# A change to a kernel

A Trainium2 kernel in Tile. Each change is traced through the code before it is run; then its result is given, and at the end why.

## The inputs

From the reference program:

~~~python
D_MODEL = 1024
BATCH = 1
SEQ = 256
DEPTH = 2
N_MIXERS = 2
N_ML_LAYERS = (DEPTH + 1) // 2
N_NSA_LAYERS = DEPTH // 2
RMS_EPS = 1e-6
LN_EPS = 1e-6
NEG_INF = -1e30
ML_INNER = 2 * D_MODEL
ML_HEADS = 4
ML_DH = ML_INNER // ML_HEADS
ML_CONV = 4
ML_QKV_BLK = 4
ML_NBLK = ML_INNER // ML_QKV_BLK
ML_CHUNK = 64
NSA_HEADS = 16
NSA_GROUPS = 4
NSA_HPG = NSA_HEADS // NSA_GROUPS
NSA_DK = 64
NSA_DV = 64
NSA_INNER = NSA_HEADS * NSA_DV
NSA_PROJ = NSA_HEADS * NSA_DK + 6 * NSA_GROUPS * NSA_DK + NSA_INNER + 3 * NSA_HEADS
ROPE_DIM = NSA_DK // 4
ROPE_THETA = 500000.0
CMP_BLOCK = 32
CMP_STRIDE = 16
CMP_HIDDEN = 2 * NSA_DK
SEL_BLOCK = 64
SEL_TOPK = 16
SEL_LOCAL = 2
SEL_FORCE = 1e9
SEL_Q_BLOCK = 16
WINDOW = 512
WIN_Q_BLOCK = 128
kernel_name = 'mlstm_nsa_interleaved_hybrid'
_drawn_inputs = setup_inputs
def setup_inputs(seed: int = 0) -> dict:
    key = jax.random.key(seed)
    ks = jax.random.split(key, 24)
    f32 = jnp.float32
    def nrm(k, shape, fan):
        return jax.random.normal(k, shape, f32) * fan ** -0.5
    def gain(k, shape):
        return 1.0 + 0.02 * jax.random.normal(k, shape, f32)
    def small(k, shape, s=0.02):
        return s * jax.random.normal(k, shape, f32)
    LM, LN = N_ML_LAYERS, N_NSA_LAYERS
    b_if = jnp.concatenate([small(ks[10], (LM, ML_HEADS), 0.1),
                            jnp.linspace(3.0, 6.0, ML_HEADS, dtype=f32)[None, :]
                            + small(ks[11], (LM, ML_HEADS), 0.01)], axis=-1)
    return {
        'x': jax.random.normal(ks[0], (BATCH, SEQ, D_MODEL), f32),
        'ml_norm': gain(ks[1], (LM, D_MODEL)),
        'ml_w_in': nrm(ks[2], (LM, D_MODEL, 2 * ML_INNER), D_MODEL),
        'ml_conv_w': nrm(ks[3], (LM, ML_CONV, ML_INNER), ML_CONV),
        'ml_conv_b': small(ks[4], (LM, ML_INNER)),
        'ml_w_q': nrm(ks[5], (LM, ML_NBLK, ML_QKV_BLK, ML_QKV_BLK), ML_QKV_BLK),
        'ml_w_k': nrm(ks[6], (LM, ML_NBLK, ML_QKV_BLK, ML_QKV_BLK), ML_QKV_BLK),
        'ml_w_v': nrm(ks[7], (LM, ML_NBLK, ML_QKV_BLK, ML_QKV_BLK), ML_QKV_BLK),
        'ml_w_if': nrm(ks[8], (LM, 3 * ML_INNER, 2 * ML_HEADS), 3 * ML_INNER),
        'ml_b_if': b_if,
        'ml_ln_w': gain(ks[12], (LM, ML_INNER)),
        'ml_skip': gain(ks[13], (LM, ML_INNER)),
        'ml_w_out': nrm(ks[14], (LM, ML_INNER, D_MODEL), ML_INNER),
        'nsa_norm': gain(ks[15], (LN, D_MODEL)),
        'nsa_w_in': nrm(ks[16], (LN, D_MODEL, NSA_PROJ), D_MODEL),
        'nsa_b_gate': small(ks[17], (LN, 3 * NSA_HEADS)),
        'nsa_cmp_pe': small(ks[18], (LN, 2, CMP_BLOCK, NSA_DK), 0.1),
        'nsa_cmp_w1': nrm(ks[19], (LN, 2, CMP_BLOCK * NSA_DK, CMP_HIDDEN), CMP_BLOCK * NSA_DK),
        'nsa_cmp_w2': nrm(ks[20], (LN, 2, CMP_HIDDEN, NSA_DK), CMP_HIDDEN),
        'nsa_w_out': nrm(ks[21], (LN, NSA_INNER, D_MODEL), NSA_INNER),
        'final_norm': gain(ks[22], (D_MODEL,)),
    }
def setup_inputs(seed=0):
    import zlib
    import numpy as np
    out = dict(_drawn_inputs(seed))
    spreads = {}
    factors = {'ml_conv_b': 3.558,
     'ml_ln_w': 5.882,
     'ml_skip': 8.0,
     'nsa_norm': 8.0,
     'nsa_b_gate': 22.888,
     'nsa_cmp_pe': 4.072,
     'final_norm': 8.0}
    for name, (base, spread) in spreads.items():
        noise = np.random.default_rng([zlib.crc32(name.encode()), seed]).standard_normal(out[name].shape)
        drawn = base * np.exp(spread * noise) if base else spread * noise
        out[name] = __import__('jax').numpy.asarray(drawn.astype(out[name].dtype))
    for name, factor in factors.items():
        out[name] = (out[name] * factor).astype(out[name].dtype)
    return out
~~~

## The kernel

This version passes the check below. Parts that the changes do not touch are left out, as marked.

~~~python
from contextlib import ExitStack
import numpy as np
import concourse.bass as bass
import concourse.tile as tile
from concourse import mybir
from concourse._compat import with_exitstack
F32 = mybir.dt.float32
F32R = mybir.dt.float32r
AF = mybir.ActivationFunctionType
OP = mybir.AluOpType
AX = mybir.AxisListType
PSUM = bass.MemoryType.PSUM
P = 128
S = 256
D = 1024
KT = D // P
NH = 4
DH = 512
H2 = 16
G = 4
NEG = -1e30
F4 = 8
M2 = 5
VA = 2
SC = 7
YM = (1,)
LOOK = 2
PSB = {"ps": 2, "pt": 2, "px": 2, "acc0": 1, "acc1": 1}
WH = 5
WR = 4
PB = 5
PV = 4
ORDER = ("c", "k", "q0", "q1", "s2", "v", "g", "d0")
MORE = 4
CG = 1
GV = ((0, 0, 0),)
NSW = 1
LAG = (0, 4)
LAGS = {1: (0, 1)}
TR = ((0, 0),)
YH = ((3, 1),)
RBA = 3
TV = (('px', 'px'), ('acc0', 'acc1'))
TC = ('px', 'px')
TK = (('acc0', 'px'),) * 3
RE = (1, 0, 1)
KE = (0, 1)
QE = (1, 1)
ZF = 1
ZT = 3
WARM = 9
N0 = 1
SQA = (2, 3)
SQP = ()
EDGES = ((1, 8), (1, 32))
XTH = 2
NOT_POOL = (0, 1, 2, 11)
BOTH = (15, 16)
BY_DMA = [(i, 1) for i in list(range(18)) + list(range(24, 48, 2)) if i not in NOT_POOL] + [(i, 0) for i in BOTH]
WI1 = range(16)
STAGES = "A0 A1 B0 A2 B1 A3 B2 B3"
_C = {}
def _cols(table, items):
    o = 0
    for name, n in items:
        table[name] = (o, o + n)
        o += n
    return o
NC_C = _cols(_C, [
    ("bm", 32), ("maskt", P), ("mask2", 2 * P),
    ("ones", 2), ("cmask", 32), ("cany", 2), ("hmask", 4), ("oh", 512),
])
_A = {}
NC_A = _cols(_A, [
    ("wqk", 128), ("wv", 64), ("wkrep", 256), ("convw", 64), ("convb", 16), ("lnw", 16),
    ("skip", 16), ("bif", 2),
])
_B = {}
NC_B = _cols(_B, [("g", 8), ("pe", 32), ("w2k", P), ("w2v", 64), ("bg", 48)])
def constants():
    c = np.zeros((P, NC_C), np.float32)
    p = np.arange(P)
    def put(name, a):
        lo, hi = _C[name]
        c[:a.shape[0], lo:hi] = a.reshape(a.shape[0], hi - lo)
    put("bm", p[:, None] // 4 == np.arange(32)[None, :])
    oh = np.zeros((64, 4, P))
    for h in range(4):
        oh[h, h] = oh[32 + h, h] = 1.0
    put("oh", oh)
    put("maskt", np.where(p[:, None] > p[None, :], NEG, 0.0))
    m = np.where(p[None, :] > p[:, None], NEG, 0.0)
    put("mask2", np.concatenate([0.0 * m, m], 1))
    put("ones", np.ones((P, 2)))
    tok = lambda a: a.reshape(2, P, -1).transpose(1, 0, 2)
    cc = np.arange(16)
    ok = (cc[None, :] * 16 + 31 <= np.arange(S)[:, None]) & (cc[None, :] < 15)
    put("cmask", tok(np.where(ok, 0.0, NEG)))
    put("cany", tok(ok.any(1, keepdims=True).astype(np.float32)))
    put("hmask", (p // 64 * 2 + p // 16 % 2)[:, None] == np.arange(4)[None, :])
    return c
def rope_rows():
    pos = np.arange(S, dtype=np.float32)
    inv = np.float32(500000.0) ** (-np.arange(0, 16, 2, dtype=np.float32) / np.float32(16))
    ang = (pos[:, None] * inv[None, :].astype(np.float32)).T
    t = np.zeros((2, 64, 2, S), np.float32)
    t[:, :, 0] = 1.0
    t[:, 0:8, 0] = t[:, 8:16, 0] = np.cos(ang)
    t[:, 0:8, 1] = -np.sin(ang)
    t[:, 8:16, 1] = np.sin(ang)
    return t.reshape(P, 2 * S)
def prep(x, ml_norm, ml_w_in, ml_conv_w, ml_conv_b, ml_w_q, ml_w_k, ml_w_v, ml_w_if, ml_b_if,
         ml_ln_w, ml_skip, ml_w_out, nsa_norm, nsa_w_in, nsa_b_gate, nsa_cmp_pe, nsa_cmp_w1,
         nsa_cmp_w2, nsa_w_out, final_norm):
    o = {}
    f = np.float32
    o["x"] = x[0]
    o["xt"] = x[0].T.reshape(KT, P, S).transpose(1, 0, 2).reshape(P, KT * S)
    o["cst"] = constants()
    a = np.zeros((P, NC_A), f)
    def put(dst, tab, name, v):
        lo, hi = tab[name]
        dst[:v.shape[0], lo:hi] = v.reshape(v.shape[0], hi - lo)
    own = lambda w: w[0].reshape(16, 32, 4, 4).transpose(1, 3, 0, 2).reshape(P, 16, 4)
    put(a, _A, "wqk", np.concatenate([own(ml_w_q), own(ml_w_k)], 2))
    put(a, _A, "wv", own(ml_w_v))
    wk = ml_w_k[0].reshape(16, 32, 16).transpose(1, 0, 2)
    put(a, _A, "wkrep", np.repeat(wk[:, None], 4, 1).reshape(P, 256))
    chan = lambda v: v.reshape(-1, P).T
    put(a, _A, "convw", ml_conv_w[0].reshape(4, 16, P).transpose(2, 0, 1))
    put(a, _A, "convb", chan(ml_conv_b[0]))
    put(a, _A, "lnw", chan(ml_ln_w[0]))
    put(a, _A, "skip", chan(ml_skip[0]))
    o["pk0"] = np.concatenate([np.eye(P, dtype=f), chan(ml_norm[0])], 1)
    put(a, _A, "bif", ml_b_if[0].reshape(2, 4).T)
    o["pka"] = a
    wif = np.repeat(ml_w_if[0].reshape(3, 16, 32, 1, 4, 8), 4, 3).transpose(0, 2, 3, 1, 4, 5).reshape(3, P, 16, 4, 8)
    o["wvbd"] = np.zeros((32, 4, 16, 32, 4), f)
    o["wvbd"][np.arange(32), :, :, np.arange(32), :] = own(ml_w_v).reshape(32, 4, 16, 4)
    o["wvbd"] = o["wvbd"].reshape(P, 16, P)
    o["wif"] = np.concatenate([np.stack([wif[0], wif[1]], 2).reshape(P, 1024), wif[2].reshape(P, 512)], 1)
    o["wi1"] = ml_w_in[0].reshape(KT, P, 16, 256).transpose(2, 1, 0, 3).reshape(16 * P, 2048)
    o["wo1"] = ml_w_out[0].reshape(4, 4, P, 2, 512).transpose(3, 0, 2, 1, 4).reshape(8 * P, 2048)
    w = nsa_w_in[0]
    q, kc, vc, ks, vs, kw, vw, z, gl = np.split(w, np.cumsum([1024] + [256] * 6 + [1024]).tolist(), 1)
    def units(m):
        n = m.shape[1]
        return m.reshape(2, 4, P, n).transpose(0, 2, 1, 3).reshape(2 * P, 4 * n)
    cat = lambda *t: np.concatenate(t, 1)
    o["wi2"] = units(cat(kc, vc))
    keys = np.stack([ks.reshape(D, G, 64), kw.reshape(D, G, 64)], 2).reshape(D, 512)
    o["wi2k"] = cat(keys, q).reshape(KT, P, 6, 256).transpose(2, 1, 0, 3).reshape(6 * P, 2048)
# ... lines 153 to 157 left out
    b = np.zeros((P, NC_B), f)
    put(b, _B, "g", chan(nsa_norm[0]))
    put(b, _B, "pe", nsa_cmp_pe[0].reshape(2, 16, P).transpose(2, 0, 1))
    put(b, _B, "w2k", cat(nsa_cmp_w2[0, 0], nsa_cmp_w2[0, 0]))
    put(b, _B, "w2v", nsa_cmp_w2[0, 1])
    put(b, _B, "bg", np.repeat(nsa_b_gate[0][None], P, 0))
    o["pkb"] = b
    o["fng"] = np.repeat(final_norm[None], P, 0)
    return {k: np.ascontiguousarray(v) for k, v in o.items()}
@with_exitstack
def trunk(ctx, tc, a, out, dbg=None):
    nc = tc.nc
    dbg = dbg or {}
    sb = ctx.enter_context(tc.tile_pool(name="sb", bufs=1))
    layer = [ExitStack()]
    pool = [layer[0].enter_context(tc.tile_pool(name="s1", bufs=1))]
    pp = ctx.enter_context(tc.tile_pool(name="pp", bufs=1, space=PSUM))
    uid = [0]
    def tile_of(pl, shape, dt=F32, tag=None, bufs=1, name=None):
        uid[0] += 1
        n = f"{name or tag}_{uid[0]}"
        return pl.tile(shape, dt, tag=tag or n, bufs=bufs, name=n)
    def T(*x, **k):
        return tile_of(pool[0], *x, **k)
    def TS(*x, **k):
        return tile_of(sb, *x, **k)
    def PS(shape=(P, 512), tag="ps", name="ps"):
        uid[0] += 1
        return pp.tile(list(shape), F32, tag=tag, bufs=PSB[tag], name=f"{name}_{uid[0]}")
    f32 = lambda t: t.bitcast(F32)
    V, A, GP, PE = nc.vector, nc.scalar, nc.gpsimd, nc.tensor
    def behind(ins, first):
        tc.add_manual_dep(ins.ins, first.ins.name, mybir.DependencyInfo(mybir.DependencyClass.NoSync, mybir.DependencyReason.DATA), reason="order")
    def split(hi, lo, src):
        A.activation(hi, src, AF.Copy)
        V.tensor_tensor(lo, src, f32(hi), op=OP.subtract)
    pk0 = TS([P, P + KT], name="pk0")
    nc.scalar.dma_start(pk0, a["pk0"])
    xt = [TS([P, 2, 512], name="x") for _ in range(2)]
    xch0 = [T([P, 4, S], tag="zt", bufs=ZT, name="xch0") for _ in range(2)]
    def load_x(i):
        k = slice(2 * i % 4, 2 * i % 4 + 2)
        nc.sync.dma_start(xch0[i // 2][:, k, :].rearrange("p k s -> p (k s)"), a["xt"][:, i * 2 * S:(i + 1) * 2 * S])
    x_cols = lambda tb, kt: xt[kt // 4][:, tb, (kt % 4) * P:(kt % 4 + 1) * P]
    n_res = _C["oh"][0]
    cst = TS([P, n_res], name="cst")
    pka = T([P, NC_A], name="pka")
    pkb = TS([P, NC_B], name="pkb")
    C = lambda n: cst[:, _C[n][0]:_C[n][1]]
    CA = lambda n: pka[:, _A[n][0]:_A[n][1]]
    CB = lambda n: pkb[:, _B[n][0]:_B[n][1]]
    ident = pk0[:, 0:P]
    gain1 = pk0[:, P:]
    def load_unit(src, row, nk, nn):
        hk = nk // 2
        halves = []
        for i in range(2):
            raw = TS([P, hk, nn], tag="wr", bufs=WR)
            hi = TS([P, hk, nn], F32R, tag="wh", bufs=WH)
            lo = TS([P, hk, nn], F32R, tag="wl", bufs=WH)
            parts = 1 if loaded else 2
            for j in range(parts):
                if not loaded:
                    load_x(2 * i + j)
                w = hk // parts
                k = slice(j * w, (j + 1) * w)
                o = i * hk + j * w
                nc.sync.dma_start(raw[:, k, :].rearrange("p k n -> p (k n)"), src[row * P:(row + 1) * P, o * nn:(o + w) * nn])
                A.activation(hi[:, k, :], raw[:, k, :], AF.Copy)
                if (len(loaded), i) in BY_DMA:
                    A.activation(lo[:, k, :], raw[:, k, :], AF.Copy, scale=-1.0)
                    GP.dma_start(out=lo[:, k, :].rearrange("p k n -> p (k n)"), in_=raw[:, k, :].rearrange("p k n -> p (k n)"), accum_op=OP.add)
                else:
                    V.tensor_tensor(lo[:, k, :], raw[:, k, :], f32(hi[:, k, :]), op=OP.subtract)
            halves.append((hi, lo))
        return halves
    plan = [(a["wi1"], i, KT, 256) for i in WI1] + [(a["wo1"], i, 4, 512) for i in range(8)]
# ... lines 235 to 243 left out
    def ahead(n):
        while len(loaded) < min(n, len(plan)):
            loaded.append(load_unit(*plan[len(loaded)]))
    def next_unit(src, row_, nn):
        i = used[0]
        used[0] += 1
        assert plan[i][0] is src and plan[i][1] == row_ and plan[i][3] == nn, (i, row_, nn)
        ahead(i + 1 + LOOK)
        return loaded[i]
# ... lines 253 to 258 left out
    for _ in range(WARM):
        PE.matmul(idle, warm, warm, start=True, stop=True)
    mhalf = TS([P, 8], name="mhalf")
    GP.memset(mhalf, -0.5)
    def rstd_of(ms, n, name):
        k = ms.shape[1]
        me = T([P, k], name=name + "me")
        V.tensor_scalar(me, ms, 1.0 / n, 1e-6, op0=OP.mult, op1=OP.add)
        r = T([P, k], name=name)
        GP.tensor_tensor(r, me, mhalf[:, 0:k], op=OP.pow)
        return r
    ahead(N0)
    def transposed(kts, src, gain):
        pss = [PS((P, 2, S), tag=("ps", "pt")[kt // 2 % 2]) for kt in kts[::2]]
        at = lambda kt: pss[(kt - kts[0]) // 2][:, kt % 2, :]
        for tb in range(2):
            for kt in kts:
                PE.transpose(at(kt)[:, tb * P:(tb + 1) * P], src(tb, kt), ident)
        scaled(kts, at, gain)
    def scaled(kts, at, gain):
        for kt in kts:
            A.activation(hh[:, kt, :], at(kt), AF.Copy, scale=gain[:, kt:kt + 1])
            V.scalar_tensor_tensor(hl[:, kt, :], at(kt), gain[:, kt:kt + 1], f32(hh[:, kt, :]),
                                   op0=OP.mult, op1=OP.subtract)
    def new_h():
        return [TS([P, KT, S], F32R, tag="hT", bufs=2) for _ in range(2)]
# ... lines 285 to 293 left out
    def squares(ss, n, tb):
        junk = T([P, 512], tag="sq", bufs=1, name="junk")
        A.activation(junk, xt[n][:, tb, :], AF.Square, accum_out=ss[:, tb, n:n + 1])
    def token_scale(ss, name):
        ms = T([P, 2], name=name + "ms")
        V.tensor_reduce(ms, ss, axis=AX.X, op=OP.add)
        return rstd_of(ms, D, name)
# ... lines 301 to 303 left out
    def token_rows(r, bank, **place):
        dg = T([P, 2, P], name="dg", **place)
        ps = PS((P, S), tag=bank)
        for tb in range(2):
            V.tensor_scalar(dg[:, tb, :], ident, r[:, tb:tb + 1], None, op0=OP.mult)
            last[0] = PE.matmul(ps[:, tb * P:(tb + 1) * P], onesq, dg[:, tb, :], start=True, stop=True)
        return ps, dg
# ... lines 311 to 313 left out
    def norm1():
        V.tensor_tensor(sq1[:, 0, :], sq1[:, 0, :], sq1[:, 1, :], op=OP.add)
        ps = PS((P, 2, 2))
        for tb in range(2):
            sums = PE.matmul(ps[:, tb, :], sq1[:, 0, tb * P:(tb + 1) * P], onesq[:, 0:2], start=True, stop=True)
        V.tensor_copy(rb1, token_rows(rstd_of(ps[:, :, 0], D, "r1"), "ps")[0])
        held[EDGES[0]] = sums
        held[EDGES[1]] = last[0]
        A.activation(rb1h, rb1, AF.Copy, scale=0.5)
    norm1()
    ahead(2)
    nc.sync.dma_start(pka, a["pka"])
    spread = lambda r: r[:, None, :].to_broadcast([P, 2, S])
    bm = C("bm")[:, None, :, None].to_broadcast([P, 4, 32, 4])
    def blockdiag(src, after):
        t = T([P, 4, P], tag="m2", bufs=M2)
        ins = V.tensor_tensor(t.rearrange("p c (n j) -> p c n j", j=4),
                        src[:, :, None, :].to_broadcast([P, 4, 32, 4]), bm, op=OP.mult)
        behind(ins, after)
        return t
    def project_channels(src, row, evac, tag="px"):
        halves = next_unit(src, row, 256)
        ps = PS((P, 2, S), tag=tag)
        lags = LAGS.get(used[0] - 1, LAG)
        def product(k, c, i):
            hi, lo = halves[k // 4]
            w = (lo if i == 2 else hi)[:, k % 4, c * P:(c + 1) * P]
            m = PE.matmul(ps[:, c, :], w, (hl if i == 1 else hh)[:, k, :], start=(k, c, i) == (0, 0, 0),
                          stop=(k, i) == (KT - 1, 2), skip_group_check=True)
            if (used[0] - 1, done_[0]) in held:
                behind(m, held[used[0] - 1, done_[0]])
            done_[0] += 1
# ... lines 346 to 352 left out
    SG, PG = S + 8, P + 8
# ... lines 354 to 360 left out
    def heads_x(h):
# ... lines 362 to 364 left out
            def evac_x(ps, x_=xin[:, 2 * u:2 * u + 2, 3:]):
                scaled_x[h] = V.tensor_tensor(x_, ps, spread(rb1), op=OP.mult)
# ... lines 367 to 369 left out
        if h == XTH:
            V.tensor_copy(pkb[:, 0:1], xin[:, 0, 3:4])
            nc.sync.dma_start(pkb, a["pkb"])
            for i in range(2):
                V.tensor_copy(xt[i][:, 0, 0:1], xin[:, 0, 3:4])
                nc.sync.dma_start(xt[i], a["x"][:, i * 512:(i + 1) * 512].rearrange("(t p) c -> p t c", p=P))
    folded = {}
    def small_weights():
        bdvs = folded["bdv"] = T([P, 16, PG], name="bdv")
        wifs = [T([P, 16, n // 128, 8], tag="zt", bufs=ZT, name="wif") for n in (1024, 512)]
        V.tensor_copy(cst[:, 0:1], sq1[:, 0, 0:1])
        nc.sync.dma_start(cst, a["cst"][:, 0:n_res])
        for t, o_, n in list(zip(wifs, (0, 1024), (1024, 512)))[::-1]:
            V.tensor_copy(t[:, 0, 0, 0:1], sq1[:, 0, 0:1])
            nc.sync.dma_start(t.rearrange("p a b c -> p (a b c)"), a["wif"][:, o_:o_ + n])
        for c, dep in ((slice(0, 4), sq1[:, 0, 0:1]), (slice(4, 16), rb1[:, 0:1])):
            V.tensor_copy(bdvs[:, c.start, 0:1], dep)
            nc.sync.dma_start(bdvs[:, c, 0:P], a["wvbd"][:, c, :])
        folded["wif"] = wifs
    def fold():
# ... lines 390 to 395 left out
        AT = T([P, 16, 4], name="AT")
        V.tensor_reduce(AT, atmp.rearrange("p c i j -> p c j i"), axis=AX.X, op=OP.add)
        def gate_weights(out, wgt, wif, nq):
            tmp = T([P, 16, nq * 4, 8], tag="f4", bufs=F4, name="wtmp")
            V.tensor_tensor(tmp, wif, wgt[:, :, :, None].to_broadcast([P, 16, nq * 4, 8]), op=OP.mult)
            V.tensor_reduce(out, tmp.rearrange("p c i g -> p c g i"), axis=AX.X, op=OP.add)
# ... lines 402 to 404 left out
    def heads_products(h):
        if h == 0:
            fold()
        xin = xins.pop(h)
        own = slice(4 * h, 4 * h + 4)
        bdq = blockdiag(folded["AT"][:, own, :], scaled_x[h])
        bdv = folded["bdv"][:, own, :]
        xc = T([P, 4, S], tag="f4", bufs=F4, name="xc")
        tap_w = lambda tap, c: convw[:, tap, 4 * h + c:4 * h + c + 1]
        for c in range(4):
            cbias = CA("convb")[:, 4 * h + c:4 * h + c + 1]
            A.activation(xc[:, c, :], xin[:, c, 0:S], AF.Identity, scale=tap_w(0, c), bias=cbias)
        for c in range(4):
            for tap in range(1, 4):
# ... lines 419 to 424 left out
        q = T([P, 4, SG], tag="r4", bufs=8, name="q")
        GP.tensor_copy(q[:, :, S:SG], folded["gq"][:, own, :])
        for c2 in range(2):
            ps = PS((P, 2, S))
            for c in range(2):
                k = 2 * c2 + c
                PE.matmul(ps[:, c, :], bdq[:, k, :], xc[:, k, :], start=True, stop=True)
            A.activation(q[:, 2 * c2:2 * c2 + 2, 0:S], ps, AF.Copy)
        v = T([P, 2, 4, PG], tag="f4", bufs=F4, name="v")
        rest = PS((P, 2, PG), tag="acc0")
        for tb in range(2):
            ps = PS((P, 3, PG), tag="pt")
            for c in range(4):
                PE.matmul(ps[:, c, :] if c < 3 else rest[:, tb, :], xin[:, c, 3 + tb * P:3 + (tb + 1) * P],
                          bdv[:, c, :], start=True, stop=True)
            A.activation(v[:, tb, 0:3, :], ps, AF.Copy)
        A.activation(v[:, :, 3, :], rest, AF.Copy)
        V.tensor_tensor(gva, gva, v[:, :, :, P:PG], op=OP.add)
        ps = PS()
# ... lines 444 to 446 left out
        sc = T([P, 384], tag="sc", bufs=SC)
        A.activation(sc[:, 0:S], ps[:, 0:S], AF.Copy, scale=DH ** -0.5)
        A.activation(sc[:, S:384], ps[:, SG:SG + P], AF.Copy, scale=DH ** -0.5)
        V.tensor_tensor(gsc, gsc, ps[:, P:P + 2 * PG].rearrange("p (t n) -> p t n", t=2)[:, :, P:PG], op=OP.add)
        xcs.append(xc)
        vs1.append(v)
        scs.append(sc)
    def silu_z1(h):
        z = zt_[h] = T([P, 4, S], name="z")
        for u in range(2):
            def evac_z(ps, z=z[:, 2 * u:2 * u + 2, :]):
                V.tensor_tensor(z, ps, spread(rb1), op=OP.mult)
                A.activation(z, z, AF.Silu)
            project_channels(a["wi1"], 8 + 2 * h + u, evac_z)
    for stage in STAGES.split():
        {"A": heads_x, "B": heads_products, "Z": silu_z1}[stage[0]](int(stage[1]))
    ident_r = TS([P, P], F32R, name="ident_r")
# ... lines 464 to 468 left out
    def split_v(h):
        vsps.append([T([P, 2, DH], F32R, tag="r4", bufs=8, name="vsp") for _ in range(2)])
        hi, lo = (t.rearrange("p t (c n) -> p t c n", c=4) for t in vsps[h])
        src = vs1[h][:, :, :, 0:P]
        A.activation(hi, src, AF.Copy)
        V.tensor_tensor(lo, src, f32(hi), op=OP.subtract)
    for h in range(VA):
        split_v(h)
    gsum = T([P, 2, 8], name="gsum")
    V.tensor_reduce(gsum, gva.rearrange("p t c g -> p t g c"), axis=AX.X, op=OP.add)
    V.tensor_tensor(gsum, gsum, gsc, op=OP.add)
# ... lines 480 to 485 left out
    row = lambda i: rows[:, i, :]
# ... lines 487 to 497 left out
    GP.memset(half1, 0.5)
    A.activation(t1, t1, AF.Tanh, scale=0.5)
    A.activation(t1, t1, AF.Ln, scale=-0.5, bias=half1)
    mn = row(1)
    V.tensor_scalar(mn, fb, 0.0, None, op0=OP.min)
    V.tensor_tensor(mn, mn, t1, op=OP.add)
    Fc = row(2)
    V.tensor_tensor_scan(Fc, mn, zrow, 0.0, OP.add, OP.add)
    V.scalar_tensor_tensor(gm[0:NH, :], ip, bif[0:NH, 0:1], Fc, op0=OP.add, op1=OP.subtract)
    Mr = row(3)
    V.tensor_tensor_scan(Mr, gm[0:NH, :], zrow, 0.0, OP.max, OP.max)
    A.activation(negm[0:NH, 0:S], Mr, AF.Copy, scale=-1.0)
    V.scalar_tensor_tensor(negm[32:32 + NH, 0:S], Mr, -1.0, f32(negm[0:NH, 0:S]), op0=OP.mult, op1=OP.subtract)
    for i in (0, 32):
        A.activation(negm[i:i + NH, S:384], f32(negm[i:i + NH, P:S]), AF.Copy)
    m_ = row(0)
    V.tensor_tensor(m_, Fc, Mr, op=OP.add)
    A.activation(gm[32:32 + NH, :], m_, AF.Exp, scale=-1.0)
    gcol = T([P, 2, 64], name="gcol")
    ps = PS((P, 2, 64))
# ... lines 518 to 521 left out
    nc.scalar.dma_start(oh_.rearrange("p h m -> p (h m)"), a["cst"][0:64, n_res:])
    oh = T([64, 4, P], F32R, tag="m2", bufs=M2, name="oh")
    GP.tensor_copy(oh, oh_)
    hns = []
    for h in range(NH):
# ... lines 527 to 530 left out
        wb = wbd[:, 0:384]
        PE.matmul(wb, oh[:, h, :], negm, start=True, stop=False)
        PE.matmul(wbd.rearrange("p (a b) -> p a b", b=P)[:, 0:3:2, :], ident_r, maskt_r, start=False, stop=True)
        w = T([P, 384], tag="sc", bufs=SC)
        A.activation(w[:, 0:S], wb[:, 0:S], AF.Exp, bias=gcol[:, 0, h:h + 1])
        A.activation(w[:, S:384], wb[:, S:384], AF.Exp, bias=gcol[:, 1, h:h + 1])
        V.tensor_tensor(w, w, scs[h], op=OP.mult)
        ws = [T([P, 384], F32R, tag="sc", bufs=SC) for _ in range(2)]
        split(*ws, w)
        w2 = T([P, P], tag="w2", bufs=2, name="w2")
        V.tensor_tensor(w2, w[:, P:S], w[:, S:384], op=OP.add)
        den = wbd[:, 384:388].rearrange("p (t n) -> p t n", t=2)
        num = [PS(tag=t) for t in (("pt", "pt"), ("acc0", "acc1"))[h % 2]]
        for tb in range(2):
            blocks = ((0, 0),) if tb == 0 else ((0, P), (1, S))
            PE.matmul(den[:, tb, :], w2 if tb else w[:, 0:P], C("ones"), start=True, stop=True)
            three = [(jb, o, i, j) for jb, o in blocks for i, j in ((0, 0), (0, 1), (1, 0))]
            for t in three:
# ... lines 549 to 564 left out
        V.tensor_tensor(t, r, r, op=OP.mult)
# ... lines 566 to 569 left out
        GP.tensor_tensor(s, r, t, op=OP.mult)
        GP.tensor_tensor(nb, nb, t, op=OP.mult)
        hn = T([P, 2, DH], tag="f4", bufs=F4, name="hn")
        for tb in range(2):
            A.activation(hn[:, tb, :], num[tb], AF.Identity, scale=s[:, tb:tb + 1], bias=nb[:, tb:tb + 1])
        hns.append(hn)
        GP.tensor_tensor(xcs[h], xcs[h], CA("skip")[:, 4 * h:4 * h + 4, None].to_broadcast([P, 4, S]), op=OP.mult)
    lnw = CA("lnw")
    ys = []
    for h in range(NH):
        z = zt_[h] if h in zt_ else T([P, 4, S], tag="zt", bufs=ZT, name="z")
        for u in range(0 if h in zt_ else 2):
            def evac_z(ps, z=z[:, 2 * u:2 * u + 2, :]):
                V.tensor_tensor(z, ps, spread(rb1h), op=OP.mult)
                A.activation(ps, z, AF.Tanh)
                V.scalar_tensor_tensor(z, ps, 1.0, z, op0=OP.add, op1=OP.mult)
            project_channels(a["wi1"], 8 + 2 * h + u, evac_z)
        y = xcs[h]
        for c2 in range(2):
            ps = PS((P, 2, S))
            for c in range(2):
                for tb in range(2):
                    PE.transpose(ps[:, c, tb * P:(tb + 1) * P],
                                 hns[h][:, tb, (2 * c2 + c) * P:(2 * c2 + c + 1) * P], ident)
            for c in range(2):
                k = 2 * c2 + c
                V.scalar_tensor_tensor(y[:, k, :], ps[:, c, :], lnw[:, 4 * h + k:4 * h + k + 1], y[:, k, :],
                                       op0=OP.mult, op1=OP.add)
        (GP if h in YM else V).tensor_tensor(y, y, z, op=OP.mult)
        yh = T([P, 4, S], F32R, tag="r4", bufs=8)
        yl = T([P, 4, S], F32R, tag="r4", bufs=8)
        A.activation(yh, y, AF.Copy)
        V.tensor_tensor(yl, y, f32(yh), op=OP.subtract)
        ys.append((yh, yl))
    def out_project(src, nq, ys, each, order, tags, before=None, merged=False):
        accs, finish = {}, []
        for n, kq in order:
            if before:
                before(n, kq)
            if kq == 0:
                accs[n] = [[(slice(i * w, (i + 1) * w), PS((P, w), tag=t)) for i, t in enumerate(ts)]
                           for ts in tags[n] for w in (512 // len(ts),)]
            halves = next_unit(src, n * nq + kq, 512)
            yh, yl = ys[kq][:2]
            def block(tb, k, part, n=n, kq=kq, halves=halves, yh=yh, yl=yl, which=(0, 1, 2)):
                hi, lo = halves[k // 2]
                lh, ll = (t[:, k, tb * P:(tb + 1) * P] for t in (yh, yl))
                first, last = kq == 0 and k == 0, kq == nq - 1 and k == 3
                cols, acc = part
                three = [(lh, hi), (lh, lo), (ll, hi)]
                if last and (n, tb) not in TR:
                    three = three[::-1]
                for i, (l, r) in enumerate(three):
                    if i not in which:
                        continue
                    PE.matmul(acc, l, r[:, k % 2, cols], start=first and i == 0, stop=last and i == 2)
# ... lines 626 to 649 left out
    def after_block(n, tb, cols):
        squares(ss2, n, tb)
    gain2 = CB("g")
    def before_unit(n, kq):
        nonlocal hh, hl
        if (n, kq) == (1, 1):
            hh, hl = new_h()
            transposed(range(4), x_cols, gain2)
    out_project(a["wo1"], 4, ys, after_block, [(n, kq) for n in range(2) for kq in range(4)],
                [(("acc0",), ("acc1",))] * 2, before_unit)
    if "x1" in dbg:
        for tb in range(2):
            for n in range(2):
                nc.sync.dma_start(dbg["x1"][tb * P:(tb + 1) * P, n * 512:(n + 1) * 512], xt[n][:, tb, :])
        return
    layer[0].close()
    pool[0] = ctx.enter_context(tc.tile_pool(name="s2", bufs=1))
    transposed(range(4, 8), x_cols, gain2)
    r2 = token_scale(ss2, "r2")
    ps, dg = token_rows(r2, "acc0", tag="p0", bufs=PB)
# ... lines 670 to 672 left out
    if RBA & 1:
        A.activation(rb8, ps, AF.Copy, scale=0.125)
    else:
        V.tensor_scalar(rb8, ps, 0.125, None, op0=OP.mult)
    rbh = T([P, S], name="rbh")
    if RBA & 2:
        A.activation(rbh, ps, AF.Copy, scale=0.5)
    else:
        V.tensor_scalar(rbh, ps, 0.5, None, op0=OP.mult)
    rp = T([P, 2], name="rp")
    V.tensor_tensor(dg, rb.rearrange("p (s r) -> p r s", r=2), ident[:, None, :].to_broadcast([P, 2, P]), op=OP.mult)
    V.tensor_reduce(rp, dg, axis=AX.X, op=OP.add)
    def project_tokens(units, nn, tokens, evac, tags=("px", "px")):
        ps = [PS(tag=t) for t in tags]
        for i, (src, r_) in enumerate(units):
            halves = next_unit(src, r_, nn)
            for k0, low in ((0, False), (0, True), (2, False), (2, True)):
                for k in (k0, k0 + 1):
                    kt = 4 * i + k
                    hi, lo = halves[k // 2]
                    for t in range(2):
                        lh, ll = tokens(hh, kt, t), tokens(hl, kt, t)
                        o_ = ps[t][:, 0:nn]
                        if low:
                            PE.matmul(o_, lh, lo[:, k % 2, :], start=False, stop=kt == KT - 1)
                        else:
                            PE.matmul(o_, lh, hi[:, k % 2, :], start=kt == 0, stop=False)
                            PE.matmul(o_, ll, hi[:, k % 2, :], start=False, stop=False)
        for t in range(2):
            evac(t, ps[t][:, 0:nn])
    blocks = lambda h_, kt, t: h_[:, kt, t * P:(t + 1) * P]
    parity = lambda h_, kt, t: h_[:, kt, :].rearrange("p (s r) -> p r s", r=2)[:, t, :]
    trig = T([P, 2, S], name="trig")
    nc.scalar.dma_start(trig.rearrange("p a s -> p (a s)"), a["rope"])
    swaps = [T([P, 2, S], name="swap") for _ in range(NSW)]
    for t in swaps:
        GP.memset(t, 0.0)
    turn = lambda i: trig[:, i, None, :].to_broadcast([P, 2, S])
    def heads8(row, rbt, out, n, tags=("px", "px")):
        rot = T([P, 4, S], tag="khl", bufs=2, name="rot")
        for u in range(2):
            sw = swaps[(2 * n + u) % NSW]
            o_, r_ = (t[:, 2 * u:2 * u + 2, :] for t in (out, rot))
            project_channels(a["wi2k"], row + u, lambda ps: V.tensor_tensor(o_, ps, spread(rbt), op=OP.mult), tags[u])
            for r in range(2):
                for j in range(2):
                    to, fr = 64 * r + 8 * j, 64 * r + 8 - 8 * j
                    nc.sync.dma_start(sw[to:to + 8], o_[fr:fr + 8])
            (GP, V)[RE[0]].tensor_tensor(r_, o_, turn(0), op=OP.mult)
            (GP, V)[RE[1]].tensor_tensor(sw, sw, turn(1), op=OP.mult)
            (GP, V)[RE[2]].tensor_tensor(r_, r_, sw, op=OP.add)
        return rot
    half = lambda t, r: t[64 * r:64 * r + 64]
    ka, kb = (T([P, G, 2, S], F32R, name=n) for n in ("ka", "kb"))
    def keys():
        rot = heads8(0, rb, T([P, 4, S], tag="khl", bufs=2, name="kraw"), 0, TK[0])
        for br in range(2):
            for r in (br, 1 - br):
                A.activation(half(ka, r)[:, :, br, :], half(rot, br), AF.Copy)
            for r in range(2):
                (GP, V)[KE[r]].tensor_tensor(half(kb, r)[:, :, br, :], half(rot, br), f32(half(ka, br)[:, :, br, :]), op=OP.subtract)
    qts, qus = [], []
    def queries(hc):
        qu = T([P, 4, S], tag="qu", bufs=2, name="qu")
        rot = heads8(2 + 2 * hc, rb8, qu, 1 + hc, TK[1 + hc])
        qt = [T([P, 4, S], F32R, tag="qt", bufs=4, name="qt") for _ in range(2)]
        for r in range(2):
            A.activation(half(qt[r], r), half(rot, r), AF.Copy)
            (GP, V)[QE[r]].tensor_tensor(half(qt[r], 1 - r), half(rot, r), f32(half(qt[r], r)), op=OP.subtract)
        qts.append(qt)
        qus.append(qu)
    gt = T([P, 2, 48], name="gt")
    gv = gt.rearrange("p t (h k) -> p t h k", k=3)
    def scores(g, c2):
        pr = {}
        sums = T([P, 2, 2, 2], tag="sums", bufs=4)
        for kk in range(2):
            for tb in range(2):
                w_ = P * (tb + 1)
                ps = PS((P, 2, S))
                o_ = ps[:, :, 0:w_]
                lq = qts[g // 2][kk][:, 2 * (g % 2) + c2, tb * P:(tb + 1) * P]
                PE.matmul(o_, lq, ka[:, g, :, 0:w_], start=True, stop=False)
                PE.matmul(o_, lq, kb[:, g, :, 0:w_], start=False, stop=True)
                nm = T([P, 2], tag="nm", bufs=4)
                p_ = T([P, 2, w_], tag=f"p{tb}", bufs=PB, name="p_")
                for br in range(2):
                    V.tensor_tensor_reduce(p_[:, br, :], ps[:, br, 0:w_], causal[:, S - w_:S], scale=-1.0, scalar=3e38,
                                           op0=OP.add, op1=OP.min, accum_out=nm[:, br:br + 1])
                    A.activation(p_[:, br, :], p_[:, br, :], AF.Exp, scale=-1.0, bias=nm[:, br:br + 1],
                                 accum_out=sums[:, kk, tb, br:br + 1])
                pr[kk, tb] = p_
        return pr, sums
    def gated(g, c2, pr_sums):
        pr, sums = pr_sums
        V.reciprocal(sums, sums)
        for (kk, tb), p_ in pr.items():
            for br in range(2):
                (V if (kk, tb, br) in GV else GP).tensor_scalar(p_[:, br, :], p_[:, br, :], sums[:, kk, tb, br:br + 1],
                                 gv[:, tb, 4 * g + 2 * c2 + kk, br + 1:br + 2], op0=OP.mult, op1=OP.mult)
        return pr
    def values(g, pr):
        two = g == G - 1
        ogs = [PS((P, 1, S), tag=f"acc{c2}") for c2 in range(2)] if two else [PS((P, 2, S), tag="acc0")]
        def gate(og, n, o):
            y = T([P, n, S], tag="y", name="y")
            og = og.rearrange("p (n s) -> p n s", n=n) if len(og.shape) == 2 else og
            o2 = o + 2 * (g % 2)
            for c in ((slice(0, P), slice(P, S)) if (g, o) in YH else (slice(0, S),)):
                V.tensor_tensor(y[:, :, c], og[:, :, c], zs[g][:, o:o + n, c], op=OP.mult)
                split(*(t[:, o2:o2 + n, c] for t in ys2[g // 2]), y[:, :, c])
        def compressed_part(og, c2, stop):
            for i in range(2):
                PE.matmul(og, vbd[i][:, g, 2 * c2:2 * c2 + 2, :].rearrange("p r d -> p (r d)"),
                          pct[g // 2][:, g % 2, :, :].rearrange("p t c -> p (t c)"),
                          start=False, stop=stop and i == 1, skip_group_check=True)
        for c2 in range(2):
            og = ogs[c2][:, 0, :] if two else ogs[0][:, c2, :]
            pt0 = [T([P, 2, S], tag="pv", bufs=PV, name="pt0") for _ in range(2)]
            pt1 = T([P, 2, 2, P], tag="pv", bufs=PV, name="pt1")
            for br in range(2):
                pt = PS((P, 2, S), tag="pt")
                for kk in range(2):
                    for tb in range(2):
                        PE.transpose(pt[:, kk, tb * P:(tb + 1) * P], pr[c2][kk, tb][:, br, 0:P], ident)
                if br == 0:
                    A.activation(pt0[br], pt, AF.Copy)
                else:
                    V.tensor_copy(pt0[br], pt)
            pt = PS((P, 2, 2, P), tag="pt")
            for br in range(2):
                for kk in range(2):
                    PE.transpose(pt[:, br, kk, :], pr[c2][kk, 1][:, br, P:S], ident)
            A.activation(pt1, pt, AF.Copy)
            for br in range(2):
                for r in range(2):
                    PE.matmul(og[64 * r:64 * r + 64, :], vv[:, 0, br, g, :], pt0[br][:, r, :],
                              start=(two or c2 == 0) and br == 0, stop=False, skip_group_check=True)
            for br in range(2):
                for r in range(2):
                    PE.matmul(og[64 * r:64 * r + 64, P:S], vv[:, 1, br, g, :], pt1[:, br, r, :],
                              start=False, stop=False, skip_group_check=True)
            if two:
                compressed_part(og, c2, True)
                gate(ogs[c2], 1, c2)
        if not two:
            for c2 in range(2):
                compressed_part(ogs[0][:, c2, :], c2, c2 == 1)
            gate(ogs[0], 2, 0)
    def silu_z(g):
        z = T([P, 2, S], tag="z", bufs=4, name="z2")
        def evac(ps):
            V.tensor_tensor(z, ps, spread(rbh), op=OP.mult)
            A.activation(ps, z, AF.Tanh)
            V.scalar_tensor_tensor(z, ps, 1.0, z, op0=OP.add, op1=OP.mult)
        project_channels(a["wi2z"], g, evac)
        zs.append(z)
    zs, pct = [], []
    pairs = [(g, c2) for g in range(G) for c2 in range(2)]
    pr = {}
    gc = T([P, 2, H2], name="gc")
    kcb = T([P, G, 2, 16], name="kcb")
    vbd = [T([P, G, 4, 64], F32R, name="vbd") for _ in range(2)]
    vv = T([P, 2, 2, G, 64], name="vv")
    gl = T([P, 2, 48], name="gl")
    def values_gates():
        for br in range(2):
            def evac_v(tb, ps, br=br):
                A.activation(vv[:, tb, br, :, :].rearrange("p g d -> p (g d)"), ps[:, 0:256], AF.Copy, scale=r2[:, tb:tb + 1])
                V.tensor_scalar(gl[:, tb, 24 * br:24 * br + 24], ps[:, 256:280], r2[:, tb:tb + 1], None, op0=OP.mult)
            project_tokens([(a["wi2v"], 2 * br), (a["wi2v"], 2 * br + 1)], 280, blocks, evac_v,
                           tags=TV[br])
        V.tensor_tensor(gt, gl, CB("bg")[:, None, :].to_broadcast([P, 2, 48]), op=OP.add)
        A.activation(gt, gt, AF.Exp, scale=-1.0)
        V.tensor_scalar(gt, gt, 1.0, None, op0=OP.add)
        V.reciprocal(gt, gt)
        V.tensor_tensor(gc, gv[:, :, :, 0], C("cany")[:, :, None].to_broadcast([P, 2, H2]), op=OP.mult)
    def compressed_keys_values():
        cs = T([P, 2, G, 2, 64], tag="khl", bufs=2, name="cs")
        project_tokens([(a["wi2"], 0), (a["wi2"], 1)], 512, parity,
                       lambda t, ps: A.activation(cs[:, :, :, t, :], ps.rearrange("p (v g d) -> p v g d", v=2, g=G), AF.Copy,
                                                  scale=rp[:, t:t + 1]), tags=TC)
        w1t = []
        for kv in range(2):
            for hf in range(2):
                t = T([P, 8, P], tag="wa", bufs=4, name="cw1")
                nc.scalar.dma_start(t.rearrange("p a b -> p (a b)"), a["cw1"][:, kv * 2048 + hf * 1024:kv * 2048 + (hf + 1) * 1024])
                w1t.append(t)
        pe_ = CB("pe").rearrange("p (v l) -> p v l", v=2)
        hps = PS((P, P), tag="acc1")
        fs = []
        for kv in range(2):
            ps = PS((P, G, P), tag="pt")
            for g in range(G):
                PE.transpose(ps[:, g, :], cs[:, kv, g, :, :].rearrange("p r d -> p (r d)"), ident)
            f = T([P, 16, G, 16], tag=("cf", "qt")[kv], bufs=(1, 4)[kv], name="fl")
            fs.append(f)
            GP.memset(f, 0.0)
            for g in range(G):
                src = ps[:, g, 0:128].rearrange("p (c l) -> p l c", l=8)
                for lh_ in range(2):
                    V.tensor_tensor(f[:, 8 * lh_:8 * lh_ + 8, g, 0:15], src[:, :, lh_:lh_ + 15],
                                    pe_[:, kv, 8 * lh_:8 * lh_ + 8, None].to_broadcast([P, 8, 15]), op=OP.add)
        for lp in range(16):
            for kv in range(2):
                PE.matmul(hps[64 * kv:64 * kv + 64, :], fs[kv][:, lp, :, :].rearrange("p g c -> p (g c)"),
                          w1t[2 * kv + lp // 8][:, lp % 8, :], start=lp == 0, stop=lp == 15)
        h1 = T([P, P], tag="t1", bufs=3, name="h1")
        V.tensor_copy(h1, hps)
        he = T([P, P], tag="t1", bufs=3, name="he")
        A.activation(he, hps, AF.Exp, scale=-1.0)
        V.tensor_scalar(he, he, 1.0, None, op0=OP.add)
        V.reciprocal(he, he)
        V.tensor_tensor(h1, h1, he, op=OP.mult)
        h1T = T([P, P], tag="t1", bufs=3, name="h1T")
        ps = PS((P, P), tag="acc1")
        PE.transpose(ps, h1, ident)
        V.tensor_copy(h1T, ps)
        GP.memset(kcb, 0.0)
        ps = PS((P, G, 16), tag="acc1")
        PE.matmul(ps.rearrange("p g c -> p (g c)"), CB("w2k"), h1T[:, 0:64], start=True, stop=True)
        for r in range(2):
            V.tensor_copy(kcb[64 * r:64 * r + 64, :, r, :], ps[64 * r:64 * r + 64, :, :])
        h1r = T([P, G, 8, 16], tag="cf", name="h1r")
        V.tensor_copy(h1r, h1T[:, 64:128].rearrange("p (g c) -> p g c", g=G)[:, :, None, :].to_broadcast([P, G, 8, 16]))
        ps = PS((P, G, 64), tag="acc1")
        for g in range(G):
            PE.matmul(ps[:, g, :], h1r[:, g, :, :].rearrange("p h c -> p (h c)"), CB("w2v"), start=True, stop=True)
        vc = [T([P, G, 64], F32R, name="vc") for _ in range(2)]
        split(*vc, ps)
        for b_, v_ in zip(vbd, vc):
            for r in range(4):
                GP.tensor_scalar(b_[:, :, r, :], f32(v_), C("hmask")[:, r:r + 1], None, op0=OP.mult)
    cmv = C("cmask").rearrange("p (t c) -> p t c", t=2)
    def compressed(hc):
        pct.append(T([P, 2, 2, P], F32R, name="pct"))
        ps = PS((P, S), tag="acc1")
        for m in range(4):
            PE.matmul(ps[32 * m:32 * m + 32, :], kcb[:, 2 * hc + m // 2, :, :].rearrange("p r c -> p (r c)"),
                      qus[hc][:, m, :], start=True, stop=True)
        st = T([P, S], tag="p0", bufs=PB, name="st")
        A.activation(st, ps, AF.Copy)
        ps = PS((P, 2, 8, 16), tag="acc1")
        for tb in range(2):
            PE.transpose(ps[:, tb, :, :].rearrange("p h c -> p (h c)"), st[:, tb * P:(tb + 1) * P], ident)
        sh = [P, 2, 8, 16]
        pc = T(sh, tag="pc")
        V.tensor_tensor(pc, ps, cmv[:, :, None, :].to_broadcast(sh), op=OP.add)
        mx = T([P, 2, 8], tag="pcm")
        bx = mx[:, :, :, None].to_broadcast(sh)
        V.tensor_reduce(mx, pc, axis=AX.X, op=OP.max)
        V.tensor_tensor(pc, pc, bx, op=OP.subtract)
        A.activation(pc, pc, AF.Exp)
        V.tensor_reduce(mx, pc, axis=AX.X, op=OP.add)
        V.reciprocal(mx, mx)
        V.tensor_tensor(mx, mx, gc[:, :, 8 * hc:8 * hc + 8], op=OP.mult)
        V.tensor_tensor(pc, pc, bx, op=OP.mult)
        ph = T([P, 8, 2, 32], F32R, tag="cf", name="ph")
        pairs_ = pc.rearrange("p t (m r) c -> p (t m) (r c)", r=2)
        A.activation(ph[:, :, 0, :], pairs_, AF.Copy)
        V.tensor_tensor(ph[:, :, 1, :], pairs_, f32(ph[:, :, 0, :]), op=OP.subtract)
        pt = PS((P, 2, 2, P), tag="acc1").bitcast(F32R)
        for tb in range(2):
            for m in range(2):
                PE.transpose(pt[:, m, tb, :], ph[:, 4 * tb + 2 * m:4 * tb + 2 * m + 2, :, :].rearrange("p m q c -> p (m q c)"), ident_r)
        A.activation(pct[hc], pt, AF.Copy)
    done = 0
    def ahead_scores(n, now):
        nonlocal done
        for pair in pairs[done:n]:
            pr[pair] = scores(*pair)
            if now:
                pr[pair] = gated(*pair, pr[pair])
        done = max(done, n)
    ungated = 0
    for step in ORDER:
        if step == "k":
            keys()
# ... lines 951 to 978 left out
    def after_block2(n, tb, cols):
        x_ = xt[n][:, tb, :]
        junk = PS(tag="pt", name="junk")
        A.activation(junk, x_, AF.Square, scale=1 / 32, accum_out=ss3[:, tb, n:n + 1])
        part = lambda i: ss3[:, tb, i:i + 1]
        if n == 0:
# ... lines 985 to 991 left out
        GP.tensor_tensor(part(1), part(1), part(0), op=OP.add)
        GP.tensor_tensor(r3, part(1), mhalf[:, 0:1], op=OP.pow)
        rows_ = slice(tb * P, (tb + 1) * P)
        o_ = T([P, 512], tag="p1", bufs=PB, name="o")
        A.activation(o_, xg[tb], AF.Copy, scale=r3)
        nc.scalar.dma_start(out[rows_, 0:512], o_)
        o_ = T([P, 512], tag="p1", bufs=PB, name="o")
        V.scalar_tensor_tensor(o_, x_, r3, fng[:, 1, :], op0=OP.mult, op1=OP.mult)
        nc.sync.dma_start(out[rows_, 512:1024], o_)
    out_project(a["wo2"], 2, ys2, after_block2, [(0, 0), (1, 0), (0, 1), (1, 1)], [(("px",), ("px",)), (("ps",), ("ps",))], merged=True)
_OUT = ((S, D), "float32")
def kernel(**inputs):
# ... lines 1004 to 1011 left out
    for name, v in arrays.items():
        feed[f"in_{name}_dram"] = v
        args[name] = nc.dram_tensor(f"in_{name}_dram", v.shape, _mybir.dt.from_np(v.dtype), kind="ExternalInput").ap()
    out = nc.dram_tensor("out_0_dram", _OUT[0], _mybir.dt.from_np(np.dtype(_OUT[1])), kind="ExternalOutput").ap()
# ... lines 1016 to 1020 left out
~~~

## The check

Each version is built for the chip and then run in the instruction-level simulator with its race detector on. The run must end, and the outputs must be finite and agree with the reference within bounds. A version can fail by a data race, a semaphore race, a deadlock, NaN or inf, wrong values, a read of memory that it has not written, or a refusal by the build. The simulator fills memory that was never written with NaN and refuses most reads of bytes that still belong to an earlier tile. Tile gives a tile its slot at its first write; tiles of one tag take their slots in the order in which the code first writes them, while other ready work may be reordered; a deadlock over slots is found when the kernel is built.

## Change 1, to the kernel above

~~~diff
--- before.py
+++ after.py
@@ -44,7 +44,6 @@
 TC = ('px', 'px')
 TK = (('acc0', 'px'),) * 3
 RE = (1, 0, 1)
-KE = (0, 1)
 QE = (1, 1)
 ZF = 1
 ZT = 3
@@ -68,7 +67,7 @@
     return o
 NC_C = _cols(_C, [
     ("bm", 32), ("maskt", P), ("mask2", 2 * P),
-    ("ones", 2), ("cmask", 32), ("cany", 2), ("hmask", 4), ("oh", 512),
+    ("ones", 2), ("cmask", 32), ("cany", 2), ("hmask", 2), ("oh", 512),
 ])
 _A = {}
 NC_A = _cols(_A, [
@@ -97,7 +96,7 @@
     ok = (cc[None, :] * 16 + 31 <= np.arange(S)[:, None]) & (cc[None, :] < 15)
     put("cmask", tok(np.where(ok, 0.0, NEG)))
     put("cany", tok(ok.any(1, keepdims=True).astype(np.float32)))
-    put("hmask", (p // 64 * 2 + p // 16 % 2)[:, None] == np.arange(4)[None, :])
+    put("hmask", (p // 16 % 2)[:, None] == np.arange(2)[None, :])
     return c
 def rope_rows():
     pos = np.arange(S, dtype=np.float32)
@@ -727,10 +726,12 @@
     def keys():
         rot = heads8(0, rb, T([P, 4, S], tag="khl", bufs=2, name="kraw"), 0, TK[0])
         for br in range(2):
-            for r in (br, 1 - br):
-                A.activation(half(ka, r)[:, :, br, :], half(rot, br), AF.Copy)
-            for r in range(2):
-                (GP, V)[KE[r]].tensor_tensor(half(kb, r)[:, :, br, :], half(rot, br), f32(half(ka, br)[:, :, br, :]), op=OP.subtract)
+            own, other = half(ka, br)[:, :, br, :], half(ka, 1 - br)[:, :, br, :]
+            A.activation(own, half(rot, br), AF.Copy)
+            nc.sync.dma_start(f32(other), f32(own))
+            lo, other = half(kb, br)[:, :, br, :], half(kb, 1 - br)[:, :, br, :]
+            V.tensor_tensor(lo, half(rot, br), f32(own), op=OP.subtract)
+            nc.sync.dma_start(f32(other), f32(lo))
     qts, qus = [], []
     def queries(hc):
         qu = T([P, 4, S], tag="qu", bufs=2, name="qu")
@@ -783,8 +784,9 @@
                 split(*(t[:, o2:o2 + n, c] for t in ys2[g // 2]), y[:, :, c])
         def compressed_part(og, c2, stop):
             for i in range(2):
-                PE.matmul(og, vbd[i][:, g, 2 * c2:2 * c2 + 2, :].rearrange("p r d -> p (r d)"),
-                          pct[g // 2][:, g % 2, :, :].rearrange("p t c -> p (t c)"),
+                pair_ = slice(64 * c2, 64 * c2 + 64)
+                PE.matmul(og, vbd[i][pair_, g, :, :].rearrange("p r d -> p (r d)"),
+                          pct[g // 2][pair_, g % 2, :, :].rearrange("p t c -> p (t c)"),
                           start=False, stop=stop and i == 1, skip_group_check=True)
         for c2 in range(2):
             og = ogs[c2][:, 0, :] if two else ogs[0][:, c2, :]
@@ -832,7 +834,7 @@
     pr = {}
     gc = T([P, 2, H2], name="gc")
     kcb = T([P, G, 2, 16], name="kcb")
-    vbd = [T([P, G, 4, 64], F32R, name="vbd") for _ in range(2)]
+    vbd = [T([P, G, 2, 64], F32R, name="vbd") for _ in range(2)]
     vv = T([P, 2, 2, G, 64], name="vv")
     gl = T([P, 2, 48], name="gl")
     def values_gates():
@@ -898,11 +900,11 @@
         ps = PS((P, G, 64), tag="acc1")
         for g in range(G):
             PE.matmul(ps[:, g, :], h1r[:, g, :, :].rearrange("p h c -> p (h c)"), CB("w2v"), start=True, stop=True)
-        vc = [T([P, G, 64], F32R, name="vc") for _ in range(2)]
-        split(*vc, ps)
-        for b_, v_ in zip(vbd, vc):
-            for r in range(4):
-                GP.tensor_scalar(b_[:, :, r, :], f32(v_), C("hmask")[:, r:r + 1], None, op0=OP.mult)
+        for r in range(2):
+            mine = C("hmask")[:, r:r + 1]
+            hi, lo = (t[:, :, r, :] for t in vbd)
+            A.activation(hi, ps, AF.Copy, scale=mine)
+            V.scalar_tensor_tensor(lo, ps, mine, f32(hi), op0=OP.mult, op1=OP.subtract)
     cmv = C("cmask").rearrange("p (t c) -> p t c", t=2)
     def compressed(hc):
         pct.append(T([P, 2, 2, P], F32R, name="pct"))
~~~

### Trace

1. Hunks in order.
- `KE` removed.
- `hmask` shrinks from 4 to 2 columns; `oh` offset and `n_res` drop by 2.
- `hmask` content becomes `p // 16 % 2 == r`.
- `keys()`: cross-half ScalarE copies and the GP/V subtracts are replaced by one A copy, one V subtract and two SBUF to SBUF DMAs per `br`, on `ka`, `kb`, `rot`.
- `compressed_part`: contraction over 64 partitions `pair_` of `vbd` and `pct`, output `og` in `acc0`/`acc1`.
- `vbd` becomes `[P, G, 2, 64]`.
- `vc` removed; `vbd` hi/lo written from PSUM `ps` (tag `acc1`) by A and V.

2. Constants. Columns: 32+128+256+2+32+2+2 = 454 = `n_res`; `oh` is 454:966. `cst` is `[P, n_res]` and `oh_` loads `a["cst"][0:64, n_res:]`, still 512 wide, since both derive from `_C`. `put` reshapes a [128, 2] mask into width 2. `KE` was used only in the removed line of `keys()` among the printed lines; lines 951 to 978 are left out.

3. Coverage of `ka` and `kb`. Trip br=0: A writes `ka[0:64,:,0,:]` from `rot[0:64]`; DMA copies it to `ka[64:128,:,0,:]`; V writes `kb[0:64,:,0,:]` = rot − hi; DMA copies to `kb[64:128,:,0,:]`. Trip br=1: the same from `rot[64:128]` into `[64:128,:,1,:]`, then to `[0:64,:,1,:]`. All four (half, br) parts of each tile are written before `scores` reads `ka[:, g, :, 0:w_]`. Values equal the old ones: both halves held the same hi and the same lo. Shapes: `half(rot, br)` is [64,4,256] and `own` is [64,4,256].

4. Is the V subtract legal? Inputs `half(rot, br)` and `f32(own)` both start at partition 64·br, as does the output, so no two-quadrant input case arises. Its DVE neighbours include the RoPE ops in `heads8` and the other trip's subtract, on whole or same-half partitions.

5. Are the DMAs legal? They are issued from SP, which is HWDGE, and the Trainium skill, "DMA: Bandwidth & Descriptors", says casts need GpSimd and a float32r destination always casts. Both sides are wrapped in `f32(...)`, so the copy is float32 to float32 with no cast. Dim 0 is 64 partitions; later dims are step 512 × 4 and step 1 × 256, inside the row. Runs are 1 KiB, 256 descriptors in total over 16 engines. The bytes moved were already rounded to float32r by the A and V writes. Whether the builder objects to a float32r matmul operand whose last writer is a float32-typed DMA: the Trainium skill does not say. No printed line shows such a check.

6. Are the DMAs ordered? The DMA reads `own` after A's write, and `scores` reads `other` after the DMA; these are tile accesses to `ka` and `kb` that Tile tracks. The two `ka` DMAs touch disjoint (half, br) regions: br=0 writes `[64:128,:,0]`, br=1 reads `[64:128,:,1]`. On the SP queue they sit with the weight loads of `load_unit`, which wait for `wr`/`wh` slots. Could a stuck weight load block them? `LOOK = 2` and `WH = 5` are unchanged; slots are released by projections that do not read `ka` at that point, and `heads8` already issues swap DMAs on SP that feed compute. `ka` and `kb` have unique tags with one buffer, so no new slot wait appears.

7. Layout of the new `vbd`. `h1r` is `[P, G, 8, 16]`, so the matmul output partition is p = h·16 + c, holding the compressed value of block c repeated 8 times. `vbd[i][p, g, r, d]` = value × (p//16 % 2 == r). Old column 2·c2+r had mask p//64 == c2 and p//16 % 2 == r. Restricting to `pair_` = 64·c2 : 64·c2+64 supplies the first condition and the new mask the second. The rows dropped were multiplied by zero before.

8. Check against `pct`. The transposed input is `ph[:, 4tb+2m : +2]` flattened as `(m q c)`, giving partition m'·64 + q·32 + r·16 + c. So p//64 = m' = c2, q is hi/lo of the probabilities, and p//16 % 2 = r. For g=0, c2=0: rows 0:64, output rows (r d) get head r's sum over q and c. For g=3, c2=1: rows 64:128 of `pct[1][:, 1]`. With i = 0, 1 all four hi/lo products are summed, as before.

9. Matmul legality. lhsT is [64, 128] (`r d` contiguous, 2×64), rhs is [64, 256], both start at partition 0 or 64, so the row tile matches; output is 128 partitions × 256. Legal.

10. Row tiles and banks. The change turns the full-array matmuls into matmuls on two row tiles, one for each c2. For g = 0, 1, 2, `two` is false and `ogs = [PS((P, 2, S), tag="acc0")]`: 2×256×4 = 2048 bytes, one bank. The closing loop `for c2 in range(2): compressed_part(ogs[0][:, c2, :], c2, c2 == 1)` issues four matmuls back to back: rows 0:64 into columns 0:256 (i=0, 1), then rows 64:128 into columns 256:512 (i=0, 1). All four write partitions 0:128, all four quadrants of the same bank. Are the second and third kept apart? The Trainium skill, "PSUM — Partial Sum Buffer", states that different row tiles cannot access one bank at the same time, that software must synchronise them, and that such a pair raises the collision error. The Trainium skill, "TensorE: Matmul & The Clock Gate", states that matmuls on different row groups run concurrently, in order only of start and end. Tile gives two TensorE instructions queue order alone. The columns are disjoint, so no data dependency exists, and no `behind` or wait stands between them; `skip_group_check=True` concerns accumulation groups. This is an unsynchronised bank conflict, first at g=0.

11. For g=3, `two` is true: c2=0 goes to `acc0`, c2=1 to `acc1`, separate banks, each preceded by full-128-row matmuls. Accumulation flags are unchanged: `start` only on the first `br == 0` matmuls.

12. New `vbd` writes. A reads `ps` with pointer scale `mine`, V reads `ps` once from PSUM plus `f32(hi)` from SBUF, the form of `scaled`; scalar and inputs start at partition 0. V depends on A through `hi`; the r=1 A read against the r=0 V read of the same bank is a two-engine same-tile pair, which Tile serialises. Both r slices are written, so no unwritten byte remains. Mask 0/1 is exact. SBUF use shrinks.

13. Weighing. Values, coverage and queues close. The float32-typed DMA into float32r tiles (step 5) is a possible refusal resting on unknown builder behaviour. The row-tile pair in one `acc0` bank (step 10) follows from printed lines and occurs for three of four groups. The forecast is a PSUM bank conflict.

Verdict before the run: it fails with a data race (chance of passing: 17 in 100).

### Result

The version failed with a data race.

~~~text
PsumBankConflict: PSUM bank conflict (core 0): PE WRITE(ps_598_3360) and the earlier PE WRITE(ps_598_3360) both use PSUM bank 5, partitions 0-31, and nothing orders them: the earlier instruction is PE instruction #1857 and engine PE is only synchronized with PE instructions through #1842. PSUM collision: two Tensor Engine matmuls from different row tiles (stationary operands at SBUF partitions 0 and 64, tiling mode 64x128) write the same PSUM bank quadrant (partitions 0-127 and 0-127) without ordering. The PE array runs different row tiles of one tiling mode concurrently; on trn2 this is NRT error 1004 (PSUM_COLLISION) at 4 or more fp32 columns per matmul and silently wrong sums at 1-2 columns.
Prior Instruction I-3420 :  PE Matmult out=[dt.float32@ps_598_3360_set:[[512, 128], [1, 256]]] in=[dt.float32r@pct_526_3076_set:[[512, 64], [1, 256]], dt.float32r@vbd_386_2199_set:[[512, 64], [1, 128]]] start_tensor_calc=False stop_tensor_calc=False tile_size=(64, 128) tile_position=(0, 0) 
Current Instruction I-3421 :  PE Matmult out=[dt.float32@ps_598_3360_set+256:[[512, 128], [1, 256]]] in=[dt.float32r@pct_526_3076_set+32768:[[512, 64], [1, 256]], dt.float32r@vbd_385_2198_set+32768:[[512, 64], [1, 128]]] start_tensor_calc=False stop_tensor_calc=False tile_size=(64, 128) tile_position=(64, 0) 
~~~

## Trying a fix

Step 10 found this: `ps_598` is the one-bank `acc0` tile, bank 5; I-3420 and I-3421 are its rows 0 and rows 64 matmuls. Giving each of the two row tiles its own bank separates them. The `two` branch already supplies that in `acc0` and `acc1`, whatever the scheduler's order.

~~~diff
--- before.py
+++ after.py
@@ -774,5 +774,5 @@
         return pr
     def values(g, pr):
-        two = g == G - 1
+        two = True
         ogs = [PS((P, 1, S), tag=f"acc{c2}") for c2 in range(2)] if two else [PS((P, 2, S), tag="acc0")]
         def gate(og, n, o):
~~~

Every group now takes the branch of g=3: partitions 0:64 write only `acc0`, partitions 64:128 only `acc1`, and each bank gets its own `start`. The new risk is one more `acc1` tile in each of three groups, beside `compressed`, with lines 951 to 978 left out; each tile is finished inside its call, so a slot deadlock is unlikely. The float32-typed copies into `ka` and `kb` already built. A hidden wrong value remains possible. Chance of passing: 88 in 100.

The patched version passed the check.

The run confirms that separate banks for the two row tiles clear the conflict; the patched version was not run on a chip. The patch cures the fault and keeps the whole change. It gives up the joint two-pair gate of g=0, 1, 2 and takes `acc1`, which `compressed` also uses; the `not two` branches are now dead. The slot forecast was open at left-out lines 951 to 978; the build found no deadlock.

## Why change 1 failed

The rule comes from the Trainium skill, "PSUM — Partial Sum Buffer": different row tiles must not write one bank at once, and software has to order them. The skill reports error 1004 from 4 fp32 columns up, and these matmuls write 256, so a chip would be harmed too (not run). In the original kernel the same loop was safe because each matmul spanned all 128 rows, so both c2 shared one full-array tile.

The trace in hindsight. Step 10 decided it, and its "first at g=0" agrees with the message: I-3420 reads `vbd` at offset 0 and I-3421 at exactly 64×512, where group g would add g×128. Step 11 already described the two-bank layout that the patch gives to every group. The doubt of step 5 is settled for the build: the float32-typed DMA into float32r tiles was accepted, and the patched version keeps it. That version also keeps the SP queue order of step 6 and the `vbd` writes of step 12. Step 6 rested on the left-out lines after `plan` and the partly left-out step loop; step 2 left open whether a left-out line used `KE`, and the passing run met none that did.

To carry over. When a change cuts a matmul's contraction to a partition slice, list the matmuls of different row tiles that have no wait between them, adjacent or not, and check whether they write the same PSUM bank and quadrant. Disjoint columns and TensorE queue order do not separate them.
